# A change to a kernel

A Trainium2 kernel in raw Bass. Each change is traced through the code before it is run; then its result is given, and at the end why.

## The inputs

From the reference program:

~~~python
D_MODEL = 1024
BATCH = 1
SEQ = 1024
DEPTH = 1
CHUNK = 64
Q_BLOCK = 128
SB_HEAD_DIM = 64
SB_WIDTH = D_MODEL // 2
SB_HEADS = SB_WIDTH // SB_HEAD_DIM
GLA_HEADS = 4
GLA_K_WIDTH = D_MODEL // 4
GLA_V_WIDTH = D_MODEL // 2
GLA_KEY_DIM = GLA_K_WIDTH // GLA_HEADS
GLA_VAL_DIM = GLA_V_WIDTH // GLA_HEADS
GLA_RANK = 16
GLA_GATE_TEMP = 16.0
N_BRANCH = 2
EPS = 1e-6
IN_SPLITS = (SB_WIDTH, SB_WIDTH, SB_WIDTH, SB_WIDTH,
             GLA_K_WIDTH, GLA_K_WIDTH, GLA_V_WIDTH, GLA_V_WIDTH,
             GLA_RANK,
             D_MODEL, D_MODEL)
N_IN = 4 * SB_WIDTH + 2 * GLA_K_WIDTH + 2 * GLA_V_WIDTH + GLA_RANK + N_BRANCH * D_MODEL
kernel_name = "stickbreak_gla_gated_hybrid"
_drawn_inputs = setup_inputs
def setup_inputs(seed: int = 0) -> dict:
    key = jax.random.key(seed)
    ks = jax.random.split(key, 12)
    f32 = jnp.float32
    x = jax.random.normal(ks[0], (BATCH, SEQ, D_MODEL), f32)
    g_pre = 1.0 + 0.02 * jax.random.normal(ks[1], (DEPTH, D_MODEL), f32)
    w_in = jax.random.normal(ks[2], (DEPTH, D_MODEL, N_IN), f32) * D_MODEL ** -0.5
    b_gate = 0.01 * jax.random.normal(ks[3], (DEPTH, N_BRANCH * D_MODEL), f32)
    w_alpha_up = jax.random.normal(ks[4], (DEPTH, GLA_RANK, GLA_K_WIDTH), f32) * GLA_RANK ** -0.5
    b_alpha_up = 0.01 * jax.random.normal(ks[5], (DEPTH, GLA_K_WIDTH), f32)
    g_gla_norm = 1.0 + 0.02 * jax.random.normal(ks[6], (DEPTH, GLA_VAL_DIM), f32)
    w_o_sb = jax.random.normal(ks[7], (DEPTH, SB_WIDTH, D_MODEL), f32) * SB_WIDTH ** -0.5
    w_o_gla = jax.random.normal(ks[8], (DEPTH, GLA_V_WIDTH, D_MODEL), f32) * GLA_V_WIDTH ** -0.5
    w_out = jax.random.normal(ks[9], (DEPTH, D_MODEL, D_MODEL), f32) * D_MODEL ** -0.5
    g_final = 1.0 + 0.02 * jax.random.normal(ks[10], (D_MODEL,), f32)
    return {"x": x, "g_pre": g_pre, "w_in": w_in, "b_gate": b_gate,
            "w_alpha_up": w_alpha_up, "b_alpha_up": b_alpha_up, "g_gla_norm": g_gla_norm,
            "w_o_sb": w_o_sb, "w_o_gla": w_o_gla, "w_out": w_out, "g_final": g_final}
def setup_inputs(seed=0):
    import zlib
    import numpy as np
    out = dict(_drawn_inputs(seed))
    spreads = {}
    factors = {'g_pre': 3.721,
     'b_gate': 28.864,
     'b_alpha_up': 24.25,
     'g_gla_norm': 23.582,
     'g_final': 8.487}
    for name, (base, spread) in spreads.items():
        noise = np.random.default_rng([zlib.crc32(name.encode()), seed]).standard_normal(out[name].shape)
        drawn = base * np.exp(spread * noise) if base else spread * noise
        out[name] = __import__('jax').numpy.asarray(drawn.astype(out[name].dtype))
    for name, factor in factors.items():
        out[name] = (out[name] * factor).astype(out[name].dtype)
    return out
~~~

## The kernel

This version passes the check below. Parts that the changes do not touch are left out, as marked.

~~~python
from contextlib import ExitStack
import concourse.bass as bass
from concourse import mybir
ALU = mybir.AluOpType
ACT = mybir.ActivationFunctionType
F32 = mybir.dt.float32
F32R = mybir.dt.float32r
I32 = mybir.dt.int32
P = 128
HALF = 512
EPS = 1e-6
D = 1024
SEQ = 1024
SBW = D // 2
HD = 64
GKW = D // 4
GVW = D // 2
DV = 128
CH = 64
RANK = 16
KT = D // P
ST = SEQ // P
PAIRS = SBW // P
NCH = SEQ // CH
COL_Q, COL_K, COL_V, COL_Z = 0, SBW, 2 * SBW, 3 * SBW
COL_GQ = 4 * SBW
COL_GK = COL_GQ + GKW
COL_GV = COL_GK + GKW
COL_GZ = COL_GV + GVW
COL_LR = COL_GZ + GVW
COL_GA = COL_LR + RANK
COL_GB = COL_GA + D
MM_HALF = KT * 3
STEPS = 18
SHARE = [13, 12, 11, 11, 11, 11, 11, 12] + [8, 8, 8, 9, 9, 10, 12, 16] + [10, 10]
assert sum(SHARE) == 8 * MM_HALF
STACK_STEPS = (9, 14)
SECOND_STEPS = (1, 3)
assert sum(SHARE[:STACK_STEPS[0]]) >= 4 * MM_HALF and sum(SHARE[:STACK_STEPS[1]]) >= 6 * MM_HALF
def plan_projection():
    work = [(j, h, k, p) for j in range(4) for h in range(2) for k in range(KT) for p in range(3)]
    steps, at = [], 0
    for share in SHARE:
        steps.append(work[at:at + share])
        at += share
    return steps
def score_parts(keys):
    parts = 1 if keys <= HALF else 2
    return parts, keys // parts
def plan_rounds():
    rounds = []
    for step in range(STEPS):
        if step in (1, 2):
            rounds.append(("v", step, step - 1))
        if 1 <= step <= 16:
            unit = step - 1
            blocks = unit % 8 + 1
            for b in range(0, blocks, 4):
                rounds.append(("w", step, unit, b, min(4, blocks - b)))
# ... lines 60 to 65 stand in the diff
def mix(name, items):
    total = (8 if name[0] == "v" else 2) * MM_HALF
    unit = total // V_UNITS.get(name, 2)
    cuts = sorted(set([at for _, at in items] + list(range(0, total + 1, unit))))
    events = []
    for a, b in zip(cuts, cuts[1:]):
        events += [ev for ev, at in items if at == a]
        events.append(("mm", name, a, b))
        if b % unit == 0:
            events.append(("ev", name, b // unit - 1))
    return events
def gla_events():
    return (
        mix("z0", [(("pre", 20), 0), (("pre", 21), 8), (("pre_lr",), 14)])
# ... lines 80 to 93 stand in the diff
PROD_BANK = (0, 1, 2, 3, 0, 2, 3)
Y_PARTS = {31: ((1, 0), (2, 0)), 32: ((3, 0), (4, 0)), 33: ((5, 0), (6, 0)), 34: ((7, 0), (7, 1)),
           35: ((1, 1), (2, 1)), 36: ((3, 1), (4, 1)), 37: ((5, 1), (6, 1))}
Y_LAST = 37
OP_STEPS = 9
WHOLE_PAIRS = 1
WHOLE_TILES = ((0, 1), (1, 1), (0, 0), (1, 0))
Y_SB_BANKS = 18
Y_BANKS = 32
def turn_numbers():
    numbers, at = {}, 0
    for ev in gla_events():
        if ev[0] in ("lrt", "kt", "out"):
            numbers[ev] = at
            at += 1
        elif ev[0] == "sc":
            numbers[ev] = at
            at += 2
    return numbers
TURN = turn_numbers()
ROUNDS = plan_rounds()
RPP = len(ROUNDS)
R0 = 2 * KT
LAST_ROUND = {r[2]: n for n, r in enumerate(ROUNDS) if r[0] == "w"}
def stickbreak_gla_hybrid(nc, x, g_pre, w_in, b_gate, w_alpha_up, b_alpha_up, g_gla_norm,
                          w_o_sb, w_o_gla, w_out, g_final, out):
    x_rows = x[0].rearrange("(t p) d -> t p d", p=P)
    out_rows = out[0].rearrange("(t p) d -> t p d", p=P)
    w_in_v = w_in[0].rearrange("(k p) c -> p k c", p=P)
    wo_sb_v = w_o_sb[0].rearrange("(k p) c -> p k c", p=P)
    wo_gla_v = w_o_gla[0].rearrange("(k p) c -> p k c", p=P)
    w_out_v = w_out[0].rearrange("(k p) c -> p k c", p=P)
    with ExitStack() as ctx:
        base = (nc.sbuf_base + 63) // 64 * 64
        K = 1024
        def at(name, kb, shape, dt=F32):
            return nc.alloc_sbuf_tensor_at(name, shape, dt, offset=base + int(kb * K))
        w_raw = at("w_raw", 0, [P, 2, KT, P])
        w_hi = at("w_hi", 8, [P, 2, KT, P], F32R)
        w_lo = at("w_lo", 16, [P, 2, KT, P], F32R)
        ident = at("ident", 24, [P, P])
        vec_rows = at("vec_rows", 25, [27, P])
        cols = at("cols", 25.5, [P, 27])
        scratch = at("scratch", 25.6875, [P, 1])
        stats = at("stats", 25.75, [P, 64])
        w_up = at("w_up", 27, [P, GKW])
        h_hi = at("h_hi", 28, [P, KT, SEQ], F32R)
        h_lo = at("h_lo", 60, [P, KT, SEQ], F32R)
        G = at("G", 92, [P, 8, SEQ])
        F = 124
        x_t = at("x_t", F, [P, ST, D])
        junk = at("junk", F + 32, [P, D])
        lr_raw = at("lr_raw", F + 80.5, [P, KT, RANK])
        lr_nat = at("lr_nat", F + 81, [P, ST, 2 * RANK])
        ramp = at("ramp", F + 38, [P, 3, P])
        w2_raw = at("w2_raw", 92, [P, KT, P])
        w2_hi = at("w2_hi", 96, [P, KT, P], F32R)
        w2_lo = at("w2_lo", 100, [P, KT, P], F32R)
        lr_p = at("lr_p", 26, [P, 256])
        wt_hi = [at("wt_hi0", 108, [P, 6, 256], F32R), at("wt_hi1", F + 8, [P, 8, 256], F32R)]
        wt_lo = [at("wt_lo0", 114, [P, 6, 256], F32R), at("wt_lo1", F + 16, [P, 8, 256], F32R)]
        stage_q = at("stage_q", F, [P, SEQ])
        stage_k = at("stage_k", F + 4, [P, SEQ])
        q_st = [at(f"q_st{e}", F + 24 + 4 * e, [P, SEQ], F32R) for e in range(2)]
        k_hi = [at(f"k_hi{e}", F + 32 + 4 * e, [P, SEQ], F32R) for e in range(2)]
        k_lo = [at(f"k_lo{e}", F + 40 + 4 * e, [P, SEQ], F32R) for e in range(2)]
        v_t = at("v_t", F + 48, [P, SEQ])
        v_st = at("v_st", F + 52, [P, 2, ST, P], F32R)
        surv = at("surv", F + 60, [P, 2, SEQ + 8])
        beta = at("beta", F + 68.125, [P, 2, SEQ])
        z_silu = at("z_silu", F + 76.25, [P, SEQ])
        diag = at("diag", 120, [P, SEQ])
        z_sig = at("z_sig", F + 80.25, [P, HALF])
        o_low = [at("o_low0", F + 82.25, [P, 256]), at("o_low1", 24.5, [P, 256])]
        reset = at("reset", F + 8, [P, SEQ])
        t12 = at("t12", F + 12, [P, 2, SEQ])
        t3 = at("t3", F + 20, [P, SEQ])
        q_dec = at("q_dec", F + 24, [P, SEQ])
        k_inv = at("k_inv", F + 28, [P, SEQ])
        k_end = at("k_end", F + 32, [P, ST, P])
        v_nat = at("v_nat", F + 36, [P, ST, 2 * DV])
        v_alt = at("v_alt", F + 4, [P, ST // 2, 2 * DV])
        state = at("state", F + 52, [P, NCH, DV])
        sT = at("sT", F + 68, [P, 2, ST, P])
# ... lines 178 to 180 left out
        vn_hi = at("vn_hi", 108, [P, KT, 2 * DV + 2 * RANK], F32R)
        vn_lo = [at("vn_lo0", 117, [P, KT // 2, 2 * DV], F32R), at("vn_lo1", F + 44, [P, KT // 2, 2 * DV], F32R)]
# ... lines 183 to 185 left out
        gate = at("gate", F + 72, [P, 2, SEQ])
# ... lines 187 to 228 left out
        def bank(name, n=1):
# ... lines 230 to 232 left out
        sc = bank("sc", 2)
        ob = [bank("ob0"), bank("ob1")]
        tr4 = [tr[0], tr[1], ob[0], ob[1]]
        first7 = [tr[0], tr[1], ob[0], ob[1], sc[:, 0:HALF], sc[:, HALF:2 * HALF], pj[1]]
        def v_rows(hp, b):
            if hp == 0:
                return v_nat[:, b, :]
            return v_alt[:, b, :] if b < ST // 2 else v_nat[:, b - ST // 2, :]
# ... lines 241 to 244 left out
        ring4 = [sc[:, 0:HALF], sc[:, HALF:2 * HALF], ob[0][:, :], ob[1][:, :]]
# ... lines 246 to 288 left out
        scored = sem("scored")
        oi_ready = sem("oi_ready")
        oi_sq = sem("oi_sq")
# ... lines 292 to 518 left out
        def _(pool):
# ... lines 520 to 541 left out
            pool.memset(sT[:, :, :, :], 0.0).then_inc(const_done, 1)
# ... lines 543 to 553 left out
        def _(pe):
# ... lines 555 to 613 left out
            def pair(i):
                plan = plan_projection()
                for step in range(STEPS):
                    if step < 16:
# ... lines 618 to 625 left out
                        for c in range(parts):
                            own, dst = slice(width * c, width * c + width), sc[:, HALF * c:HALF * c + width]
# ... lines 628 to 683 left out
            def value_product(name, m):
                t, k, p = m // MM_HALF, m % MM_HALF // 3, m % 3
                per = ST // V_UNITS[name]
                c = BANKS[name] + t // per
                if m == 0:
                    pe.wait_ge(lo_done, V_TILES[name][1] + 1)
                    pe.wait_ge(lr_split, 2)
                if m % (per * MM_HALF) == 0:
                    pe.wait_ge(proj_free, c - 1)
                width = 2 * DV + (2 * RANK if name == "v0" and p != 1 else 0)
                c0 = 256 * (t % per)
                moving = vn_lo[k // 4][:, k % 4, :] if p == 1 else vn_hi[:, k, 0:width]
                mm = pe.matmul(pj[c % 2][:, c0:c0 + width], (h_lo if p == 2 else h_hi)[:, k, P * t:P * t + P], moving,
                               start=(k == 0 and p == 0), stop=(k == KT - 1 and p == 2), skip_group_check=True)
                if m % (per * MM_HALF) == per * MM_HALF - 1:
                    mm.then_inc(proj_ready, 1)
            for ev in gla_events():
                kind = ev[0]
                if kind == "mm":
                    name = ev[1]
                    for m in range(ev[2], ev[3]):
                        if name[0] == "v":
                            value_product(name, m)
                        else:
                            h = m // MM_HALF
                            projection(TILE_NO[name], TILE_NO[name] % 2, BANKS[name] + h, h,
                                       (h, m % MM_HALF // 3, m % 3))
                elif kind == "lrt":
                    n = R3 + TURN[ev]
                    pe.wait_ge(proj_free, BANKS["v0"] + V_UNITS["v0"])
                    pe.wait_ge(tr_free, n - 1)
                    for g in range(2):
                        mm = pe.transpose(tr[n % 2][:, P * g:P * g + P],
                                          lr_nat[:, 4 * g:4 * g + 4, :].rearrange("p j r -> p (j r)"), ident[:, :])
                    mm.then_inc(tr_ready, 1)
                elif kind == "alpha":
                    hp = ev[1]
                    if hp == 0:
                        pe.wait_ge(up_loaded, 128)
                        pe.wait_ge(o_free, 2 + 8 * PAIRS)
                        pe.wait_ge(tr_free, R3 + TURN["lrt",] + 1)
                    else:
                        pe.wait_ge(oi_free, 4)
                    for j in range(4):
                        own = slice(2 * RANK * j, 2 * RANK * j + 2 * RANK)
                        pe.matmul(ring4[j][:, 0:256], w_up[own, P * hp:P * hp + P], lr_p[own, :],
                                  start=True, stop=True).then_inc(alpha_ready, 1)
                elif kind == "kt":
                    hp, r = ev[1:]
                    pe.wait_ge(dve_step, 7 * hp + 7)
                    turn(R3 + TURN[ev], t3[:, :], 4 * r)
                elif kind == "sc":
                    n = R3 + TURN[ev]
                    pe.wait_ge(tr_free, n)
                    for b in range(ST):
                        for e in range(2):
                            for cc in range(2):
                                s0 = P * b + CH * cc
                                mm = pe.matmul(tr[(n + e) % 2][CH * cc:CH * cc + CH, CH * b:CH * b + CH],
                                               k_inv[HD * e:HD * e + HD, s0:s0 + CH],
                                               q_dec[HD * e:HD * e + HD, s0:s0 + CH], start=True, stop=True,
                                               skip_group_check=True)
                            if b == ST - 1:
                                mm.then_inc(tr_ready, 1)
                elif kind == "kv":
                    hp = ev[1]
                    pe.wait_ge(alpha_free, 4 * hp + 4)
                    pe.wait_ge(tr_free, R3 + TURN["kt", hp, 1] + 1)
                    name = "v1" if hp else "v0"
                    pe.wait_ge(proj_free, BANKS[name] + V_UNITS[name])
                    for c in range(NCH - 1):
                        row, b = CH * (c % 2), c // 2
                        kvs = ring4[c % 2 + 2 * (b // 4)][:, P * (b % 4):P * (b % 4) + P]
                        for e in range(2):
                            mm = pe.matmul(kvs[HD * e:HD * e + HD, :], k_end[row:row + CH, b, HD * e:HD * e + HD],
                                           v_rows(hp, b)[row:row + CH, DV * e:DV * e + DV], start=True, stop=True,
                                           skip_group_check=True)
                        if c in (7, NCH - 2):
                            mm.then_inc(kv_ready, 1)
                elif kind == "o":
# ... lines 764 to 784 stand in the diff
                                                       q_dec[own, CH * c:CH * c + CH], state[own, c, :],
                                                       start=False, stop=(j == 3), skip_group_check=True)
                                    if j == 3 and h == 1:
                                        mm.then_inc(oi_ready, 1)
                elif kind == "gm":
                    for m in range(ev[1], ev[2]):
                        g, m = m // (2 * MM_HALF), m % (2 * MM_HALF)
                        if m == 0:
                            pe.wait_ge(lo_done, N4 + g + 1)
                        if g == 0 and m % MM_HALF == 0:
                            pe.wait_ge(proj_free, BANKS_END - 1 + m // MM_HALF)
                        gate_product((N4 + g) % 2, 2 * g, m)
                elif kind == "out":
                    hp, r = ev[1:]
                    pe.wait_ge(oi_free, 4 * hp + 4)
                    turn(R3 + TURN[ev], o_nat[hp][:, r // 2, :, :].rearrange("p b q -> p (b q)"), 4 * (r % 2))
            pe.wait_ge(oi_free, 8)
            def y_products(c, slot, side, br, h):
                for k in range(4):
                    for p in range(3):
                        mm = pe.matmul(ring4[c % 4], (w_lo if p == 2 else w_hi)[:, slot, 4 * side + k, :],
                                       (g_lo if p == 1 else g_hi)[:, G_SLOT[4 * br + k], HALF * h:HALF * h + HALF],
                                       start=(k == 0 and p == 0), stop=(k == 3 and p == 2))
                mm.then_inc(y_ready, 1)
            pe.wait_ge(lo_done, 31)
            for h in range(2):
                for br in range(2):
                    pe.wait_ge(gs_lo, 4 * br + 4)
                    y_products(2 * h + br, 0, br, br, h)
            for n, parts in Y_PARTS.items():
                pe.wait_ge(lo_done, n + 1)
                for side in range(2):
                    for h in range(2):
                        c = 4 * (n - 30) + 2 * side + h
                        if c < 8:
                            pe.wait_ge(y0_free, c - 3)
                        else:
                            pe.wait_ge(y_copied, c - 7)
                        y_products(c, n % 2, side, parts[side][1], h)
            b11 = (h_hi[:, 0:4, 0:HALF], h_lo[:, 0:4, 0:HALF])
            b21 = (h_hi[:, 4:8, 0:HALF], h_lo[:, 4:8, 0:HALF])
            b22 = (h_hi[:, 4:8, HALF:SEQ], h_lo[:, 4:8, HALF:SEQ])
            t1_op = (h_hi[:, 0:4, HALF:SEQ], h_lo[:, 0:4, HALF:SEQ])
            moving = [b11, (t2_op[0][:, :, :], t2_op[1][:, :, :]), t1_op, (t3_op[0][:, :, :], t3_op[1][:, :, :]), b21,
                      b22, (t4_op[0][:, :, :], t4_op[1][:, :, :])]
            T_LO = {1: 12, 2: 12, 3: 12, 6: 16}
            def gate_block(v, j):
                bank_of = gate_banks[v % 2][PROD_BANK[j]]
                if v == 0 and j in T_LO:
                    pe.wait_ge(t_lo, T_LO[j])
                if v == 0 and j == 0:
                    pe.wait_ge(gate_free, 6)
                if v == 0 and j in (2, 3):
                    pe.wait_ge(tr_free, R_END)
                if v == 1 and j < 4:
                    pe.wait_ge(y_copied, Y_BANKS - 4)
                if v >= 2 and j == 0:
                    pe.wait_ge(sig_a, 2 * (v - 2) + 1)
                if v >= 2 and j in (1, 2, 3):
                    pe.wait_ge(comb, 5 * (v - 2) + (1, 4, 5)[j - 1])
                if j == 4:
                    pe.wait_ge(p1_copied, v + 1)
                if j in (5, 6):
                    pe.wait_ge(comb, 5 * v + j - 3)
                pe.wait_ge(item_lo, NP * v + j + 1)
                for k in range(4):
                    for p in range(3):
                        mm = pe.matmul(bank_of, (gw_lo if p == 2 else gw_hi)[j][:, k, :], moving[j][p == 1][:, k, :],
                                       start=(j < 4 and k == 0 and p == 0), stop=(k == 3 and p == 2),
                                       skip_group_check=True)
                mm.then_inc(prod_done, 1)
            for v in range(NP):
                for j in range(NP):
                    gate_block(v, j)
            for c, (t, e) in enumerate(WHOLE_TILES):
                part = 1 - e
                if c == 0:
                    pe.wait_ge(comb, 5 * (NP - 1))
                    pe.wait_ge(sig_a, 2 * (NP - 1))
                if c >= 4:
# ... lines 865 to 886 left out
            def out_block(p, o):
# ... lines 888 to 899 left out
                for j in range(4):
                    for q in range(3):
                        mm = pe.matmul(bank_of, (om_lo if q == 2 else om_hi)[o][:, 3 - j, :],
                                       out_moving[o][q == 1][:, j, :], start=(o < 4 and j == 0 and q == 0),
                                       stop=(j == 3 and q == 2), skip_group_check=True)
# ... lines 905 to 910 left out
            def last_out_block(o, own=slice(0, HALF), spare=0):
# ... lines 912 to 917 left out
                for j in range(4):
                    for q in range(3):
                        mm = pe.matmul(bank_of[:, own], (om_lo if q == 2 else om_hi)[o][:, 3 - j, :],
                                       out_moving[o][q == 1][:, j, own],
                                       start=(o not in (4, 5) and j == 0 and q == 0), stop=(j == 3 and q == 2),
                                       skip_group_check=True)
# ... lines 924 to 929 left out
        def _(act):
# ... lines 931 to 996 left out
            def pair(i, last):
# ... lines 998 to 1000 left out
                for step in range(STEPS):
                    if step < 16:
# ... lines 1003 to 1005 left out
                        scores = sc[:, :].rearrange("p (c w) -> p c w", c=2)[:, 0:parts, 0:width]
# ... lines 1007 to 1048 left out
                            g = unit % 8 // 2
                            act.wait_ge(tr_ready, RPP * i + R0 + n + 1)
                            act.activation(wt_hi[g % 2][:, b0:b0 + nb, P * (unit % 2):P * (unit % 2) + P],
                                           tr[n % 2][:, 0:P * nb].rearrange("p (b q) -> p b q", q=P),
                                           ACT.Copy).then_inc(tr_act, 1)
            with act.Fori(0, PAIRS - 1) as i:
                pair(i, False)
            pair(PAIRS - 1, True)
            act.wait_ge(o_free, 2 + 8 * PAIRS)
            act.wait_ge(g_done, 8 * PAIRS)
            def gz_sigmoid(c, h):
                act.wait_ge(proj_ready, c + 1)
                act.wait_ge(proj_free, c)
                act.activation(gz_sig[:, :], pj[h][:, :], ACT.Sigmoid).then_inc(proj_act, 1)
            SLOT_DONE = {20: 38, 21: 38, 22: 38, 23: 40, 24: 48, 25: 48, 26: 50, 27: 52, 28: 58}
            def prefetch(n):
                if n in (20, 21, 24, 25):
                    act.wait_ge(raw_loaded[n % 2], 16 * loads_of(n))
                    act.wait_ge(proj_ready, SLOT_DONE[n])
                    act.activation(vn_hi[:, :, P * (n % 2):P * (n % 2) + P], w_raw[:, n % 2, :, :], ACT.Copy)\
                        .then_inc(hi_done, 1)
                else:
                    high_part(n, n % 2, loads_of(n), proj_ready, SLOT_DONE[n])
            def body_evacuate(name, u):
                c = BANKS[name] + u
                if name[0] == "z":
                    gz_sigmoid(c, u)
                elif name == "v0":
                    act.wait_ge(proj_ready, c + 1)
                    act.activation(v_nat[:, u, :], pj[c % 2][:, 0:2 * DV], ACT.Copy).then_inc(proj_act, 1)
                elif name == "v1":
                    stage(v_rows(1, 2 * u), c, 0, c % 2)
                else:
                    act.wait_ge(dve_step, 3)
                    stage(stage_q, c, u, u)
            def copy_round(n, dst):
                act.wait_ge(tr_ready, n + 1)
                act.activation(dst, tr[n % 2][:, 0:256].rearrange("p (b d) -> p b d", d=P), ACT.Copy)\
                    .then_inc(tr_act, 1)
            def split_g(k):
                act.activation(g_hi[:, G_SLOT[k], :], G[:, k, :], ACT.Copy).then_inc(gs_hi, 1)
            def gate_half(g, h):
                act.wait_ge(gate_ready, 2 * g + h + 1)
                act.activation(gate[:, g, HALF * h:HALF * h + HALF], pj[h][:, :], ACT.Sigmoid,
                               bias=cols[:, 8 + 8 * g:9 + 8 * g]).then_inc(gate_free, 1)
            def y_high(n, done_sem, done):
                act.wait_ge(half_loaded[n % 2], 16 * ((n - 28) // 2))
                high_part(n, n % 2, loads_of(n), done_sem, done)
            t1, t2 = t12[:, 0, :], t12[:, 1, :]
            for ev in gla_events():
                kind = ev[0]
                if kind == "pre":
                    prefetch(ev[1])
                elif kind == "pre_lr":
                    act.wait_ge(lr_loaded, 16)
                    act.activation(vn_hi[:, :, 2 * DV:2 * DV + RANK], lr_raw[:, :, :], ACT.Copy).then_inc(lr_split, 1)
                elif kind == "ev":
                    body_evacuate(ev[1], ev[2])
                elif kind == "alpha":
                    hp = ev[1]
                    for j in range(4):
                        act.wait_ge(alpha_ready, 4 * hp + j + 1)
                        act.activation(t1.rearrange("p (g j s) -> p j g s", g=2, j=4)[:, j, :, :],
                                       ring4[j][:, 0:256].rearrange("p (g s) -> p g s", g=2), ACT.Abs,
                                       bias=cols[:, 24 + hp:25 + hp]).then_inc(alpha_abs, 1)
                elif kind == "log1":
                    s0 = 5 * ev[1]
                    act.wait_ge(alpha_abs, 4 * ev[1] + 4)
                    act.activation(t1, t1, ACT.Exp, scale=-1.0).then_inc(act_step, 1)
                    act.wait_ge(act_step, s0 + 1)
                    act.activation(t1, t1, ACT.Ln, bias=1.0).then_inc(act_step, 1)
                elif kind == "log2":
                    act.wait_ge(dve_step, 7 * ev[1] + 2)
                    act.activation(t2, t1, ACT.Exp, scale=1.0 / 16).then_inc(act_step, 1)
                    act.activation(t3[:, :], t1, ACT.Exp, scale=-1.0 / 16).then_inc(act_step, 1)
                elif kind == "decay":
                    act.wait_ge(dve_step, 7 * ev[1] + 6)
                    act.activation(t2, t2, ACT.Exp, scale=1.0 / 16).then_inc(act_step, 1)
                elif kind == "kt":
                    copy_round(R3 + TURN[ev], k_end[:, 4 * ev[2]:4 * ev[2] + 2, :])
# ... lines 1129 to 1135 stand in the diff
                            .then_inc(oi_sq, 1)
                elif kind == "norm":
                    act.wait_ge(oi_sum, 4 * ev[1] + 4)
                    act.activation(stats[:, 32:48], stats[:, 16:32], ACT.Sqrt, bias=stats[:, 63:64],
                                   scale=1.0 / DV).then_inc(sq_done, 1)
                elif kind == "gate":
                    high_part(N4 + 1, (N4 + 1) % 2, loads_of(N4 + 1), proj_ready, BANKS_END)
                elif kind == "gev":
                    gate_half(0, ev[1])
                elif kind == "gs":
                    split_g(ev[1])
                elif kind == "y30":
                    y_high(30, gate_ready, 2)
            act.wait_ge(tr_free, R_END)
            for k in range(5, 8):
                split_g(k)
            a11, a12 = graw[:, 0, 0:4, :], graw[:, 0, 4:8, :]
            a21, a22 = graw[:, 1, 0:4, :], graw[:, 1, 4:8, :]
            item_src = [a11, s2t[:, :, :], a21, s3t[:, :, :], a12, s4t[:, :, :], a22]
            def wout_high(c):
                e, kk = c // 4, 2 * (c % 4)
                act.wait_ge(wout_loaded[c], 16)
                act.wait_ge(prod_done, NP * (NP - 1) + (4 if e else 2))
                act.activation(wout_hi[e][:, kk:kk + 2, :], wout_raw[c][:, :, :], ACT.Copy).then_inc(wout_h, 1)
            def split_m0(part):
                ks = slice(1, KT) if part == 0 else slice(0, 1)
                act.wait_ge(m_ready, 2)
                act.wait_ge(m_step, 3 * NP if part else 3 * (NP - 1))
                act.wait_ge(prod_done, NP * (NP - 1) + 2)
                act.activation(m_hi[0][:, ks, :], mT[:, ks, 0:P], ACT.Copy).then_inc(mt_hi, 1)
            gate_half(1, 0)
            gate_half(1, 1)
            y_high(31, gate_ready, 4)
            def copy_y(n, b):
                c = 4 * (n - 31) + b
                act.wait_ge(y_ready, c + 5)
                if c == 0:
                    act.wait_ge(m_ready, 2)
                if c >= 2:
                    act.wait_ge(y_stored[c % 2], 16 * (c // 2))
                act.activation(y_ring[:, c % 2, :], ring4[c % 4], ACT.Copy).then_inc(y_copied, 1)
            t1_hi = h_hi[:, 0:4, HALF:SEQ]
            def high_t(q, dst, src):
                act.wait_ge(t_raw, q)
                act.activation(dst, src, ACT.Copy).then_inc(t_hi, 1)
            def high_item(v, j):
                if j in (0, 4, 6):
                    act.wait_ge(graw_loaded, 32 * v + 32)
                else:
                    act.wait_ge(s_ready, 4 * v + (0, 3, 2, 1, 0, 4)[j])
                if v:
                    act.wait_ge(prod_done, NP * (v - 1) + j + 1)
                else:
                    act.wait_ge(y_ready, Y_SB_BANKS if j < 2 else Y_BANKS)
                    if j == 4:
                        act.wait_ge(lo_done, Y_LAST)
                act.activation(gw_hi[j][:, :, :], item_src[j], ACT.Copy).then_inc(item_hi, 1)
            for n in range(31, Y_LAST + 1):
                if n < Y_LAST:
                    y_high(n + 1, y_ready, 4 * (n - 30))
                k = n - 31
                copy_y(n, 0)
                if k < 4:
                    high_t(3 * k + 1, t3_op[0][:, k, :], tt[:, 2, :])
                elif n in (35, 36):
                    high_t(2 * n - 57, t4_op[0][:, 2 * n - 70, :], tt4[:, 0, :])
                copy_y(n, 1)
                if k < 4:
                    high_t(3 * k + 2, t1_hi[:, k, :], tt[:, 1, :])
                    high_t(3 * k + 3, t2_op[0][:, k, :], tt[:, 0, :])
                elif n in (35, 36):
                    high_t(2 * n - 56, t4_op[0][:, 2 * n - 69, :], tt4[:, 2, :])
                copy_y(n, 2)
                if n == Y_LAST:
                    high_item(0, 0)
                    high_item(0, 1)
                copy_y(n, 3)
            def finish_b(v):
                act.wait_ge(comb, 5 * v + 5)
                act.activation(gates2[:, 1, 0:HALF], gates2[:, 1, 0:HALF], ACT.Sigmoid,
# ... lines 1216 to 1369 left out
        def _(dve):
# ... lines 1371 to 1517 left out
            def body_evacuate(name, u):
# ... lines 1519 to 1523 left out
                elif name == "v0":
                    dve.wait_ge(proj_act, c + 1)
                    dve.tensor_copy(lr_nat[:, u, :], pj[c % 2][:, 2 * DV:2 * DV + 2 * RANK]).then_inc(proj_free, 1)
                elif name == "v1":
                    dve.wait_ge(proj_act, c + 1)
                    dve.tensor_copy(v_rows(1, 2 * u + 1), pj[c % 2][:, 256:HALF]).then_inc(proj_free, 1)
# ... lines 1530 to 1540 left out
            for ev in gla_events():
                kind = ev[0]
                if kind == "pre":
# ... lines 1544 to 1546 left out
                elif kind == "pre_lr":
                    dve.wait_ge(lr_split, 1)
                    dve.tensor_tensor(vn_hi[:, :, 2 * DV + RANK:2 * DV + 2 * RANK], lr_raw[:, :, :],
                                      vn_hi[:, :, 2 * DV:2 * DV + RANK].bitcast(F32), ALU.subtract)\
# ... lines 1551 to 1590 left out
                elif kind == "kt":
                    hp, r = ev[1:]
                    copy_round(R3 + TURN[ev], R3 + 2 * hp + r, k_end[:, 4 * r + 2:4 * r + 4, :])
                elif kind == "sc":
                    for e in range(2):
                        n = R3 + TURN[ev] + e
                        dve.wait_ge(tr_ready, n + 1)
                        for cc in range(2):
                            own = slice(CH * cc, CH * cc + CH)
                            ins = dve.copy_predicated(sT[own, e, :, own], mask8[own, :, :].bitcast(I32),
                                                      tr[n % 2][own, :].rearrange("p (b q) -> p b q", q=CH))
                        ins.then_inc(tr_free, 1)
                elif kind == "st":
# ... lines 1604 to 1615 left out
                elif kind == "oi":
# ... lines 1617 to 1622 left out
                elif kind == "norm":
# ... lines 1624 to 1632 left out
                elif kind == "gs":
# ... lines 1634 to 1636 left out
                elif kind == "gate":
                    low_part(N4 + 1, (N4 + 1) % 2)
                elif kind == "out":
                    hp, r = ev[1:]
                    n, e, cc = R3 + TURN[ev], r % 2, r // 2
                    dve.wait_ge(proj_free, BANKS["z3" if hp else "z1"] + 2)
                    dve.wait_ge(tr_ready, n + 1)
                    by_row = [buf.rearrange("p (b c s) -> p c b s", b=ST, c=2)[:, cc, :, :]
# ... lines 1645 to 1654 left out
            for h in range(2):
                hs = slice(HALF * h, HALF * h + HALF)
                for br in range(2):
                    dve.wait_ge(y_ready, 2 * h + br + 1)
                    dve.tensor_tensor(y_g[h][:, br, :], ring4[2 * h + br], gate[:, br, hs], ALU.mult)\
# ... lines 1660 to 1997 left out
~~~

## The check

Each version is built for the chip and then run in the instruction-level simulator with its race detector on. The run must end, and the outputs must be finite and agree with the reference within bounds. A version can fail by a data race, a semaphore race, a deadlock, NaN or inf, wrong values, a read of memory that it has not written, or a refusal by the build. The simulator fills memory that was never written with NaN and refuses most reads of bytes that still belong to an earlier tile.

## Change 1, to the kernel above

~~~diff
--- before.py
+++ after.py
@@ -60,6 +60,7 @@
     return rounds
 BANKS = {"z0": 38, "v0": 40, "z1": 48, "k1": 50, "v1": 52, "z2": 56, "z3": 58}
 BANKS_END = 60
+BANK_NO = [1, 3, 4, 2]
 V_UNITS = {"v0": 8, "v1": 4}
 TILE_NO = {"z0": 19, "z1": 22, "k1": 23, "z2": 26, "z3": 27}
 V_TILES = {"v0": (20, 21), "v1": (24, 25)}
@@ -80,14 +81,14 @@
         + mix("v0", [(("pre", 22), 60), (("pre", 23), 100)])
         + mix("z1", [(("lrt",), 4), (("pre", 24), 5), (("alpha", 0), 8), (("log1", 0), 25)])
         + mix("k1", [(("log2", 0), 2), (("pre", 25), 25), (("decay", 0), 25), (("end", 0), 26)])
-        + mix("v1", [(("kt", 0, 0), 4), (("kt", 0, 1), 12), (("sc", 0), 22), (("kv", 0), 24), (("st", 0, 0, 8), 25),
-                     (("st", 0, 8, 15), 31), (("pre", 26), 60), (("o", 0), 88), (("oi", 0), 92), (("norm", 0), 97), (("pre", 27), 98),
+        + mix("v1", [(("kt", 0, 0), 4), (("kt", 0, 1), 12), (("sc", 0), 24), (("kv", 0), 24), (("st", 0, 0, 8), 25),
+                     (("st", 0, 8, 15), 31), (("pre", 26), 60), (("o", 0), 88), (("oi", 0), 88), (("norm", 0), 97), (("pre", 27), 98),
                      (("alpha", 1), 168)])
         + mix("z2", [(("out", 0, 0), 1), (("out", 0, 1), 4), (("out", 0, 2), 8), (("out", 0, 3), 12), (("log1", 1), 13),
                      (("log2", 1), 25)])
         + mix("z3", [(("pre", 28), 0), (("decay", 1), 1), (("end", 1), 2), (("kt", 1, 0), 26), (("kt", 1, 1), 31),
-                     (("sc", 1), 36), (("kv", 1), 40), (("st", 1, 0, 8), 41), (("st", 1, 8, 15), 42)])
-        + [("gate",), ("gm", 0, 22), ("o", 1), ("gm", 22, 24), ("oi", 1), ("gs", 0), ("gev", 0), ("gs", 1), ("gm", 24, 48),
+                     (("sc", 1), 40), (("kv", 1), 40), (("st", 1, 0, 8), 41), (("st", 1, 8, 15), 42)])
+        + [("gate",), ("gm", 0, 22), ("o", 1), ("oi", 1), ("gm", 22, 24), ("gs", 0), ("gev", 0), ("gs", 1), ("gm", 24, 48),
            ("norm", 1), ("y30",), ("gs", 2), ("gev", 1), ("gm", 48, 68), ("out", 1, 0), ("gm", 68, 72), ("out", 1, 1),
            ("gs", 3), ("gm", 72, 76), ("out", 1, 2), ("gm", 76, 80), ("out", 1, 3), ("gs", 4), ("gm", 80, 96)])
 NP = 7
@@ -764,21 +765,25 @@
                     hp = ev[1]
                     pe.wait_ge(tr_free, R3 + TURN["sc", hp] + 2)
                     pe.wait_ge(state_done, (NCH - 1) * (hp + 1))
-                    for e in range(2):
+                    for own_rows in (False, True):
                         for j in range(4):
                             for h in range(2):
                                 for cc in range(2):
+                                    e = cc if own_rows else 1 - cc
                                     b, rows = 2 * j + h, slice(CH * cc, CH * cc + CH)
                                     mm = pe.matmul(ring4[2 * cc + e][CH * h:CH * h + CH, P * j:P * j + P],
-                                              sT[rows, e, b, rows], v_rows(hp, b)[rows, DV * e:DV * e + DV],
-                                              start=(j == 0), stop=False, skip_group_check=True)
-                    mm.then_inc(scored, 1)
+                                                   sT[rows, e, b, rows], v_rows(hp, b)[rows, DV * e:DV * e + DV],
+                                                   start=(j == 0), stop=False, skip_group_check=True)
+                        if not own_rows:
+                            mm.then_inc(scored, 1)
                 elif kind == "oi":
-                    pe.wait_ge(scored, ev[1] + 1)
-                    for j in range(4):
-                        for cc in range(2):
+                    for own_rows in (True, False):
+                        if not own_rows:
+                            pe.wait_ge(scored, ev[1] + 1)
+                        for j in range(4):
                             for h in range(2):
-                                for e in range(2):
+                                for cc in range(2):
+                                    e = cc if own_rows else 1 - cc
                                     c, own = 2 * (2 * j + h) + cc, slice(HD * e, HD * e + HD)
                                     if c:
                                         mm = pe.matmul(ring4[2 * cc + e][CH * h:CH * h + CH, P * j:P * j + P],
@@ -1129,7 +1134,7 @@
                 elif kind == "oi":
                     for r in range(4):
                         n = 4 * ev[1] + r
-                        act.wait_ge(oi_ready, n + 1)
+                        act.wait_ge(oi_ready, 4 * ev[1] + BANK_NO[r])
                         if r >= 2:
                             act.wait_ge(oi_sum, n - 1)
                         act.activation(t3[:, HALF * (r % 2):HALF * (r % 2) + HALF], ring4[r], ACT.Square)\
~~~

### Trace

1. The diff, hunk by hunk.
 - Constants: adds `BANK_NO = [1, 3, 4, 2]`, a list of `oi_ready` offsets for ring4 banks 0 to 3.
 - `gla_events`: `("sc", 0)` goes from 22 to 24 and `("oi", 0)` from 92 to 88 in v1; `("sc", 1)` goes from 36 to 40 in z3; `("oi", 1)` now precedes `("gm", 22, 24)`.
 - PE "o": the outer loop over e becomes a loop over `own_rows`, with e = 1 - cc and then e = cc. `scored` is incremented after the first pass only.
 - PE "oi": a pass with e = cc without a wait, then `scored`, then a pass with e = 1 - cc. `oi_ready` is incremented in a new order.
 - ACT "oi": the wait becomes `4 * ev[1] + BANK_NO[r]`.

2. Event lists. `mix` emits the items of one position in list order, so at 24 the order is sc, kv, and at 88 it is o, oi. v1 has 8*24 = 192 products in units of 48, with evacuations at 48, 96, 144 and 192. Neither 22..24 nor 88..92 contains one. z3 has 48 products with evacuations at 24 and 48; 36..40 contains none. The relative order of lrt, kt, sc and out is unchanged, so `TURN` keeps its numbers. PE, ACT and DVE walk the same list, and the moves only change what PE products lie between. ACT and DVE keep their own event order: v1 has no ACT or DVE work between 88 and 92, and gm has none in the printed ACT and DVE loops. No wait cycle arises there.

3. Does kv directly behind sc clash? sc writes `tr[(n + e) % 2]` from rows HD*e, so each tr bank gets one row tile. kv writes `ring4[c % 2 + 2 * (b // 4)]` from rows CH*(c % 2): banks 0 and 2 from row 0, banks 1 and 3 from row 64. The banks are disjoint from tr, and no bank gets two row tiles. kv's own waits (`alpha_free`, `tr_free`, `proj_free`) are untouched.

4. The "o" passes by hand. The bank is 2*cc + e; the row tile is 64*cc.
 - First pass (e = 1 - cc): cc=0 gives bank 1, row 0; cc=1 gives bank 2, row 64.
 - Second pass (e = cc): cc=0 gives bank 0, row 0; cc=1 gives bank 3, row 64.
 Together they cover the same 32 (e, b, cc) products as before: 2 passes × 4 j × 2 h × 2 cc. Each bank appears in one pass only and has one row tile within it. Bank 1 last held kv results from row 64, yet "o" waits for `state_done` at 15*(hp+1), which requires the kv results to be consumed.

5. Accumulation bits. Could a later `start` clear a group in progress? `start=(j == 0)` fires for h=0 (partitions 0..63, quadrants 0 and 1) and h=1 (64..127, quadrants 2 and 3), once per bank and half. The Trainium skill's PSUM page says such a start clears the bits of the whole bank over the written quadrants only. For bank 0: j=0 h=0 clears the lower half, j=0 h=1 the upper; j=1..3 then find clear bits at columns 128j and overwrite. Nothing starts again in that bank before oi. The oi products use `start=False` on columns whose bits are set, so they add.

6. The "oi" passes. The row tile is now 64*e, from `state[own, c, :]`.
 - First pass (e = cc): bank 0 from row 0, bank 3 from row 64. "o" wrote those banks from row 0 and row 64 too. Same bank and same row tile, hence queue order. The PSUM page warns only about different row tiles in one bank, and the tensor page says that matmuls start and complete in program order.
 - Second pass (e = 1 - cc): cc=0 gives bank 1 from row 64, while "o" used row 0; cc=1 gives bank 2 from row 0, while "o" used row 64. These are the dangerous pairs, and `pe.wait_ge(scored, ev[1] + 1)` stands before them.

7. Is `scored` enough when only one matmul carries it? The last one of the first "o" pass is j=3, h=1, cc=1: bank 2, row 64. Bank 1's last product was issued just before it, and completion is in program order, so both banks are finished. The increment comes once per hp, at 1 and 2, and the waits ask 1 and 2. The second "o" pass is absent from it, but nothing in the second oi pass touches banks 0 or 3. The only printed waiter on `scored` is this one. That question closes on the printed code.

8. First trip and middle trip of oi: j=0, h=0, cc=0 gives c=0, skipped in both passes, leaving pure "o" values in banks 0 and 1. j=2, h=1, cc=1 gives c=11, columns 256..383, partitions 64..127, matching b=5 in "o". The indices agree.

9. `oi_ready` counts. The increment sits at j=3, h=1, for each cc: the first pass gives bank 0 → 1, bank 3 → 2; the second gives bank 1 → 3, bank 2 → 4. c is 14 and 15 there, so none is skipped. `BANK_NO[r]` for r = 0, 1, 2, 3 is 1, 3, 4, 2: exact. For hp=1, base 4 gives 5, 7, 8, 6. ACT reads bank 0 while PE is in bank 3, 1 or 2, which are other banks. At r=3 the wait for 2 is met already, since r=2 demanded 4.

10. Deadlock through ACT? `oi_sum` at n-1 for r >= 2 needs DVE's work on r-2. PE's oi waits for nothing from ACT or DVE, so ACT at r=1 is always fed. The DVE "oi" lines are left out. If DVE follows `oi_sq`, ACT's r order carries the right bank. DVE and ACT reading one bank at once would itself be a collision, which favours such a wait; the printed lines show no other waiter on `oi_ready`.

11. Lifetimes. ACT's squares write t3, read earlier by the kt transposes; `oi_ready` is behind those on PE in program order. DVE's sT and state writes of hp 1 come only after hp 1's `tr_ready` or kv, which PE issues after oi(0). v_nat is read by o(0) at 88; its reuse by v1 begins with the evacuation at 144, behind in PE order. `alpha` for hp 1 waits for `oi_free` 4 at 168, still after oi(0). For hp 1, gm products go to pj banks, not ring4, and have no row-tile pair with oi.

12. Forecast. The riskiest new access is the oi pass on banks 0 and 3 without a wait straight behind "o"; it closes because e = cc makes both row tiles equal, so program order suffices. The crossed banks 1 and 2 are closed by `scored`. What remains is the hidden DVE oi block, where a direct `oi_ready` wait would read bank 1 too early. A pass is expected.

Verdict before the run: it passes the check (chance of passing: 88 in 100).

### Result

The version passed the check.

## Why change 1 passed

A near version failed with a data race:

~~~text
PsumBankConflict: PSUM bank conflict (core 0): Activation READ(sc) and the earlier PE WRITE(sc) both use PSUM bank 5, partitions 0-31, and nothing orders them: the earlier instruction is PE instruction #2403 and engine Activation is only synchronized with PE instructions through #2391.
Prior Instruction I-2640 :  PE Matmult out=[dt.float32@sc_set+896:[[1024, 64], [1, 128]]] in=[dt.float32@state_99_set+132608:[[2048, 64], [1, 128]], dt.float32@q_dec_94_set+66304:[[1024, 64], [1, 64]]] start_tensor_calc=False stop_tensor_calc=True tile_size=(64, 64) tile_position=(64, 0) 
[cut]
~~~

From that version to this one:

~~~diff
--- before.py
+++ after.py
@@ -61,4 +61,5 @@
 BANKS = {"z0": 38, "v0": 40, "z1": 48, "k1": 50, "v1": 52, "z2": 56, "z3": 58}
 BANKS_END = 60
+BANK_NO = [1, 3, 4, 2]
 V_UNITS = {"v0": 8, "v1": 4}
 TILE_NO = {"z0": 19, "z1": 22, "k1": 23, "z2": 26, "z3": 27}
@@ -1134,5 +1135,5 @@
                     for r in range(4):
                         n = 4 * ev[1] + r
-                        act.wait_ge(oi_ready, n + 1)
+                        act.wait_ge(oi_ready, 4 * ev[1] + BANK_NO[r])
                         if r >= 2:
                             act.wait_ge(oi_sum, n - 1)
~~~

The weakest point is the match between the order in which PE finishes the banks and the order in which ACT reads them. PE's `oi` increments `oi_ready` at j=3, h=1: bank 0 brings 1, bank 3 brings 2, bank 1 brings 3, bank 2 brings 4. ACT reads `ring4[0]` to `ring4[3]` in turn, so `act.wait_ge(oi_ready, 4 * ev[1] + BANK_NO[r])` with `[1, 3, 4, 2]` gives each read its own bank's count.

The near version waited for `n + 1`. At r=1 that is count 2, which bank 3 supplies while bank 1 is still being written. The message fits: `sc_set+896` is columns 384 to 511 of the second `sc` half, so `ring4[1]` at j=3. `state` offset 132608 is row 64, c=12, so e=1 and the second pass. From #2391, likely bank 3's last product, twelve matmuls (c=0 skipped) lead to #2403.

The rule comes from the message and the PSUM page: two engines on one bank and quadrant must be ordered. On the PE side, `pe.wait_ge(scored, ev[1] + 1)` precedes the pass in which banks 1 and 2 change row tile. The first pass keeps e = cc, so banks 0 and 3 keep theirs and queue order serves. A run without `scored` is not run.

On a chip. No chip run of this version is shown, and a pass in the simulator leaves that open.

The trace in hindsight. The forecast was right. Step 9 decided it: the counts 1, 3, 4, 2 recount correctly, and they are what the near version lacked. Steps 6 and 7 closed the row tile risk. Step 12 ranked the unwaited PE pass as riskiest; the run of the near version points to the ACT wait instead.

Step 10 rested on the left-out DVE `oi` block, and step 11 on left-out lines for `state` writes and for the banks of `gate_product`. The pass settles, for the simulator, the doubt that DVE might read bank 1 too early; the code of that block stays unseen.

To carry over. When a producer's loop is reordered so that its banks finish in another order under one counting semaphore, recount which bank each value stands for and check every consumer's threshold against the bank it reads. Check too that any bank whose row tile changes between two PE passes of one tiling mode on the same quadrants has a semaphore wait or an explicit drain between them.
